# A change to a kernel

A Trainium2 kernel in raw Bass. Each change is traced through the code before it is run; then its result is given, and at the end why.

## The inputs

From the reference program:

~~~python
D_MODEL = 1024
BATCH = 1
SEQ = 256
DEPTH = 2
GRID_W = 64
CTX_LEN = 256
F32 = jnp.float32
EPS = 1e-6
HY_WIDTH = 256
POOL_WINDOWS = (2, 4, 8, 16)
POOL_WIDTH = 256
POOL_GROUP = POOL_WIDTH // len(POOL_WINDOWS)
MLA_HEADS = 8
QK_NOPE = 64
QK_ROPE = 32
V_DIM = 64
Q_LORA = 384
KV_LORA = 256
MLA_WIDTH = MLA_HEADS * V_DIM
D_MIX = HY_WIDTH + POOL_WIDTH + MLA_WIDTH
IN_WIDTH = 3 * HY_WIDTH + POOL_WIDTH + Q_LORA + KV_LORA + QK_ROPE
IN_SPLITS = (3 * HY_WIDTH,
             3 * HY_WIDTH + POOL_WIDTH,
             3 * HY_WIDTH + POOL_WIDTH + Q_LORA,
             3 * HY_WIDTH + POOL_WIDTH + Q_LORA + KV_LORA)
SM_SCALE = (QK_NOPE + QK_ROPE) ** -0.5
ROPE_THETA = 10000.0
Q_BLOCK = 128
SHORT_CONV = 3
FILT_EMB = 33
FILT_BANDS = (FILT_EMB - 1) // 2
FILT_HIDDEN = 64
DECAY_TARGET = 1e-2
FAST_DECAY_PCT = 0.3
SLOW_DECAY_PCT = 1.5
D_FF = 2816
N_EXPERTS = 8
TOP_K = 2
EXPERT_FF = 2816
N_DENSE = (DEPTH + 1) // 2
N_MOE = DEPTH // 2
~~~

The reference program's inputs, by name, type and shape:

~~~text
x: float32 [1, 256, 1024]
c: float32 [1, 1024]
ctx: float32 [1, 256, 1024]
c_ctx: float32 [1024]
norm1_g: float32 [2, 1024]
norm2_g: float32 [2, 1024]
w_ada: float32 [2, 1024, 6144]
b_ada: float32 [2, 6144]
w_in: float32 [2, 1024, 1696]
hy_short_w: float32 [2, 3, 768]
hy_short_b: float32 [2, 768]
filt_w1: float32 [2, 33, 64]
filt_b1: float32 [2, 64]
filt_freq1: float32 [2, 64]
filt_w2: float32 [2, 64, 64]
filt_b2: float32 [2, 64]
filt_freq2: float32 [2, 64]
filt_w3: float32 [2, 64, 512]
hy_bias: float32 [2, 256]
pool_w: float32 [2, 4, 64, 64]
pool_scale: float32 [2, 256]
q_norm_g: float32 [2, 384]
w_uq: float32 [2, 384, 768]
kv_norm_g: float32 [2, 256]
w_ukv: float32 [2, 256, 1024]
w_out: float32 [2, 1024, 1024]
ffn_wg: float32 [1, 1024, 2816]
ffn_wu: float32 [1, 1024, 2816]
ffn_wd: float32 [1, 2816, 1024]
moe_router: float32 [1, 1024, 8]
moe_wg: float32 [1, 8, 1024, 2816]
moe_wu: float32 [1, 8, 1024, 2816]
moe_wd: float32 [1, 8, 2816, 1024]
final_g: float32 [1024]
~~~

## The kernel

This version passes the check below. Parts that the changes do not touch are left out, as marked.

~~~python
import math
from contextlib import ExitStack
import concourse.bass as bass
import numpy as np
from concourse import mybir
F32 = mybir.dt.float32
F32R = mybir.dt.float32r
U32 = mybir.dt.uint32
I32 = mybir.dt.int32
ALU = mybir.AluOpType
ACT = mybir.ActivationFunctionType
AX = mybir.AxisListType
P = 128
D = 1024
L = 256
DEPTH = 2
KD = D // P
# ... lines 18 to 31 left out
NE = 8
FC = FF // 256
FH = 64
FE = 33
GRAN = 2048
RING = 3
FIRST_RING = 5
BEFORE = 4
XRING = 2 * RING
# ... lines 41 to 45 left out
PAR = {}
# ... lines 47 to 52 left out
def ffn_order():
    order = []
    for s in range(FC):
        order += [("gu", s, 0), ("gu", s, 1)]
        if s:
            order.append(("d", s - 1, 0))
    return order + [("d", FC - 1, 0)]
def beside():
    slots = [(None, None, None)]
    for n in range(12):
        slots += [("ada", n, 0), ("ada", n, 1)]
        if n < 8:
# ... lines 65 to 83 stand in the diff
class Steps:
    def __init__(self, table, key):
# ... lines 86 to 94 left out
def build(nc, io, table):
    with ExitStack() as ctx:
        def sb(name, shape, dt=F32):
            return ctx.enter_context(nc.sbuf_tensor(name, shape, dt))
        XT = sb("XT", [P, KD, 512])
        hT_hi = sb("hT_hi", [P, KD, 512], F32R)
        hT_lo = sb("hT_lo", [P, KD, 512], F32R)
        raw = sb("raw", [P, RING, GRAN])
        w_hi = sb("w_hi", [P, RING, GRAN], F32R)
        w_lo = sb("w_lo", [P, RING, GRAN], F32R)
# ... lines 105 to 108 left out
        ones = sb("ones", [P, P])
# ... lines 110 to 118 left out
        iota8 = sb("iota8", [P, NE])
# ... lines 120 to 135 left out
        PS = ctx.enter_context(nc.psum_tensor("PS", [P, 8, 512], F32))
        def sem(name):
# ... lines 138 to 144 stand in the diff
            loaded[f"pool {l}"] = (sem(f"pool_tables_loaded{l}"), 32)
            loaded[f"mla {l}"] = (sem(f"attention_weights_loaded{l}"), 64)
        x_hi, x_lo, x_used = sem("x_hi"), sem("x_lo"), sem("x_used")
        x_silu, x_h = sem("x_silu"), sem("x_h")
        x_turned, x_thi, x_tlo = sem("x_turned"), sem("x_turned_hi"), sem("x_turned_lo")
        x_pick, x_gather = sem("x_pick"), sem("x_gather")
        x_ghi, x_glo = sem("x_gathered_hi"), sem("x_gathered_lo")
        x_pickT, x_pickTs = sem("x_pickT"), sem("x_pickT_saved")
        x_y, x_z, x_add = sem("x_y_saved"), sem("x_spread"), sem("x_added")
        NGR = 3 * FC
        x_full = [sem(f"x_full{i}") for i in range(XRING)]
        def after(name):
            return table["count"].get(name, (None, 1))[1]
# ... lines 158 to 229 left out
        before = A(16512, P)
# ... lines 231 to 234 left out
        def x_raw(n):
            n = n % XRING
            return raw[:, n, :] if n < RING else more_raw[n - RING]
        plan = stream_plan()
        gindex = {}
        counts = {}
        for g, (kind, e, i) in enumerate(plan):
            n = counts.get((kind, e, i), 0)
            counts[(kind, e, i)] = n + 1
            gindex[(kind, e, i, n)] = g
# ... lines 245 to 251 stand in the diff
            users[p].append(g)
        whole, slot, slot_before, in_slot, splits = [], [], [], [None] * RING, 0
        for g, (kind, l, i) in enumerate(plan):
            whole.append(kind == "ada" and l == 0)
            s = None if whole[g] else splits % RING
            slot.append(s)
            slot_before.append(None if whole[g] else in_slot[s])
# ... lines 259 to 264 stand in the diff
        fpos = {x: i for i, x in enumerate(order)}
        def width(kind):
            return 4 * HB if kind == "inb" else GRAN
        def source(kind, e, i):
            return io[kind][e, i]
        blk = ctx.enter_context(nc.Block())
        side = beside()
        def turn_at(b):
            kind, n, half = side[b - 1] if b else (None, None, None)
            return n if kind == "ada" and half else None
        def filter_at(b):
            kind, n, half = side[b]
            return n if kind == "filter" else None
# ... lines 278 to 283 left out
        def _(eng):
            did = Steps(table, "pe")
            state = {"next": 0, "last": [None] * 8}
            def bank(job, b=None):
                if b is None:
# ... lines 289 to 296 left out
            def granule(g):
                eng.wait_ge(dve_done, after(f"lo {g}"))
# ... lines 299 to 303 left out
            def group(l, n, half, o):
                g = gindex[("ada", l, 2 * n + half, 0)]
                hi, lo = granule(g)
                for k in range(4):
                    kk = 4 * half + k
                    mm(o[0:4, :], cs[:, kk, 0:4], hi[:, 512 * k:512 * k + 512], start=kk == 0, stop=False)
                    i = mm(o[0:4, :], cs[:, kk, 0:4], lo[:, 512 * k:512 * k + 512], start=False, stop=kk == 7)
                i.then_inc(pe_done, 1)
                did(f"used {g}", f"ada {l} {n}")
            def plain_group(n, half):
                if half == 0:
                    eng.wait_ge(act_done, after("cpad"))
                    state["plain"] = bank(f"ada 0 {n}", {10: 4, 11: 5}.get(n))
                o = state["plain"]
                g = gindex[("ada", 0, 2 * n + half, 0)]
# ... lines 319 to 324 left out
                did(f"used {g}", f"ada 0 {n}")
# ... lines 326 to 334 left out
                i.then_inc(pe_done, 1)
                did(f"modT {l} {n}")
# ... lines 337 to 347 stand in the diff
                    eng.wait_ge(*loaded[f"hy {l}"])
                    mm(bank(f"f1 {l}", b)[0:FH, 0:L], fw1[0:FE, :], featT[0:FE, :], start=True, stop=True).then_inc(pe_done, 1)
                    did(f"f1 {l}")
                if n == 4:
                    eng.wait_ge(act_done, after(f"sin1 {l}"))
                    mm(bank(f"f2 {l}", b)[0:FH, 0:L], fw2[0:FH, :], farg[0:FH, 0, :], start=True, stop=True).then_inc(pe_done, 1)
                    did(f"f2 {l}")
                if n in (5, 6):
                    t = n - 5
                    eng.wait_ge(act_done, after(f"sin2 {l}"))
                    mm(bank(f"f3 {l} {t}", b), farg[0:FH, 1, P * t:P * t + P], fw3[0:FH, :], start=True, stop=True).then_inc(pe_done, 1)
                    did(f"f3 {l} {t}")
                if n == 7:
                    eng.wait_ge(*loaded["start"])
                    eng.wait_ge(dve_done, after(f"habs {l}"))
                    o = bank(f"fn {l}", b)
                    for ct in range(2):
                        for t in range(2):
                            i = mm(o[:, ct:ct + 1], fsc[:, t, P * ct:P * ct + P], ones[:, 0:1], start=t == 0, stop=t == 1)
                    i.then_inc(pe_done, 1)
                    did(f"fn {l}")
                if n in (8, 9):
                    ft = n - 8
                    s = slice(P * ft, P * ft + P)
                    o = bank(f"fA {l} {ft}", b)
                    for t in range(2):
                        mm(o[:, 0:L], Cf[:, t, s], hp[:, t, :], start=t == 0, stop=t == 1)
                    for t in range(2):
                        basis = Sz0[:, t, :] if ft == 0 else Sf[:, t, s]
                        i = mm(o[:, L:2 * L], basis, hm[:, t, :], start=t == 0, stop=t == 1)
                    i.then_inc(pe_done, 1)
                    did(f"fA {l} {ft}")
                if n == 10:
                    o = bank(f"fD {l}", b)
                    for t in range(2):
                        i = mm(o[:, 0:L], Cn0[:, t, :], hp[:, t, :], start=t == 0, stop=t == 1)
                    i.then_inc(pe_done, 1)
                    did(f"fD {l}")
            def norm_sum(l, w, streams):
                eng.wait_ge(dve_done, after(f"ssum {l} {w}"))
                o = bank(f"ss {l} {w}", 6 if w == 2 else None)
                for t in tiles_of(streams):
                    i = mm(o[:, t:t + 1], ssum[:, P * t:P * t + P], ones[:, 0:1], start=True, stop=True)
                i.then_inc(pe_done, 1)
                did(f"ss {l} {w}")
            def norm_spread(l, w, streams):
                o = bank(f"rs {l} {w}", 7 if w == 2 else None)
                for t in tiles_of(streams):
                    eng.wait_ge(dve_done, after(f"dg {l} {w} {t}"))
                    i = mm(o[:, P * t:P * t + P], ones[:, :], dgs[:, t, :], start=True, stop=True)
                i.then_inc(pe_done, 1)
                did(f"rs {l} {w}")
            def project_in(l, streams):
                sp = span(streams)
                g = gindex[("ina", l, 0, 0)]
                hi, lo = granule(g)
                os = [bank(f"u {l} {ct}") for ct in range(2)]
                for k in range(KD):
                    eng.wait_ge(dve_done, after(f"hT {l} 1 {k}"))
                    for ct in range(2):
                        s = slice(256 * k + P * ct, 256 * k + P * ct + P)
                        i = split3(os[ct][:, sp], hi[:, s], lo[:, s], hT_hi[:, k, sp], hT_lo[:, k, sp], k == 0, k == 7)
                        if k == 7:
                            i.then_inc(pe_done, 1)
                            did(f"u {l} {ct}", f"used {g}")
                for ct in range(2, 6):
                    g = gindex[("ina", l, ct // 2, 0)]
                    hi, lo = granule(g)
# ... lines 416 to 423 left out
                for b in range(2):
                    ts = tiles_of(streams) if b == 0 else range(NT)
                    os = {t: bank(f"B {l} {b} {t}") for t in ts}
                    for half in range(2):
                        g = gindex[("inb", l, 2 * b + half, 0)]
                        hi, lo = granule(g)
# ... lines 430 to 478 left out
            def pooling(l, streams):
# ... lines 480 to 482 left out
                eng.wait_ge(*loaded[f"pool {l}"])
# ... lines 484 to 503 left out
            def latents(l, streams):
# ... lines 505 to 533 left out
                eng.wait_ge(*loaded[f"mla {l}"])
# ... lines 535 to 614 left out
            def project_out(l, streams):
                sp = span(streams)
                for j in range(KD):
                    g = gindex[("out", l, j // 2, 0)]
                    hi, lo = granule(g)
# ... lines 620 to 629 left out
            def feed_forward():
                def gate_up(b, f, between):
# ... lines 632 to 635 left out
                    for k in range(KD):
# ... lines 637 to 640 left out
                        for j, x in enumerate(fs):
                            hi, lo = ws[j]
# ... lines 643 to 648 left out
                def down(b, s, between):
                    g = gindex[("ffn", 0, b, 0)]
                    hi, lo = granule(g)
# ... lines 652 to 665 left out
                for b, (kind, s, half) in enumerate(order):
# ... lines 667 to 677 left out
                    kind, n, half = side[b]
# ... lines 679 to 704 left out
            def route():
# ... lines 706 to 718 left out
            def rank():
                eng.wait_ge(*loaded["route"])
# ... lines 721 to 773 left out
            def expert_pass(i, par, follows):
# ... lines 775 to 778 left out
                def gate_up(s, half):
                    j = fpos[("gu", s, half)]
                    hi, lo = granule_of(j)
# ... lines 782 to 796 left out
                def down(s):
                    j = fpos[("d", s, 0)]
                    hi, lo = granule_of(j)
# ... lines 800 to 825 left out
            eng.wait_ge(*loaded["condition"])
            for l in range(DEPTH):
# ... lines 828 to 842 left out
                norm_sum(l, 2, streams)
                if l == 0:
                    plain_group(10, 1)
                norm_spread(l, 2, streams)
# ... lines 847 to 849 left out
                else:
                    route()
# ... lines 852 to 856 left out
                    eng.wait_ge(dve_done, after("plan"))
# ... lines 858 to 870 left out
        def _(eng):
# ... lines 872 to 874 left out
            def upto(g):
                while split["next"] <= min(g, NG - 1):
                    n = split["next"]
                    w = width(plan[n][0])
                    split["next"] += 1
                    if whole[n]:
                        continue
                    if slot_before[n] is not None:
                        eng.wait_ge(pe_done, after(f"used {slot_before[n]}"))
                    eng.wait_ge(raw_full[place[n]], 16 * use[n])
                    nc.scalar.copy(w_hi[:, slot[n], 0:w], raw_at(n)[:, 0:w]).then_inc(act_done, 1)
                    did(f"hi {n}")
            def condition():
                eng.wait_ge(*loaded["condition"])
# ... lines 889 to 895 left out
            def save_row(l, n):
                eng.wait_ge(pe_done, after(f"ada {l} {n}"))
                o = bank_of(f"ada {l} {n}")
# ... lines 899 to 906 left out
                did(f"row {l} {n}", f"read ada {l} {n}")
# ... lines 908 to 920 stand in the diff
                    eng.wait_ge(dve_done, after(f"arg{i} {l}"))
                    act(farg[0:FH, i - 1, :], fsc[0:FH, 0, :], ACT.Sin).then_inc(act_done, 1)
                    did(f"sin{i} {l}")
                if n in (5, 6):
                    t = n - 5
                    eng.wait_ge(dve_done, after(f"hfil {l} {t}"))
                    act(fsc[:, t, :], hfil[:, t, 0:L], ACT.Abs).then_inc(act_done, 1)
                    did()
                    if n == 6:
                        eng.wait_ge(pe_done, after(f"f3 {l} 1"))
                        for t in range(2):
                            act(farg[:, t, :], hfil[:, t, L:2 * L], ACT.Abs).then_inc(act_done, 1)
                            did(f"abs {l}")
                if n in (8, 9):
                    ft = n - 8
                    eng.wait_ge(pe_done, after(f"fA {l} {ft}"))
                    o = bank_of(f"fA {l} {ft}")
                    nc.scalar.copy(HA[:, ft, :], o[:, 0:L]).then_inc(act_done, 1)
                    did()
                    nc.scalar.copy(HBs[:, ft, :], o[:, L:2 * L]).then_inc(act_done, 1)
                    did(f"read fA {l} {ft}")
                if n == 10:
                    eng.wait_ge(pe_done, after(f"fD {l}"))
                    o = bank_of(f"fD {l}")
                    nc.scalar.copy(HD0, o[:, 0:L]).then_inc(act_done, 1)
                    did(f"read fD {l}", f"H {l}")
            def square(l, w, streams, k):
                if w == 2:
                    eng.wait_ge(dve_done, after(f"res1 {l} {k}"))
                elif l == 1:
                    eng.wait_ge(dve_done, after(f"res2 {FC - 1} {k}"))
                if k >= 2:
                    eng.wait_ge(dve_done, after(f"summed {l} {w} {k - 2}"))
                sp = span(streams)
                act(sq[:, k % 2, sp], XT[:, k, sp], ACT.Square).then_inc(act_done, 1)
                did(f"sq {l} {w} {k}")
            def deviation(l, w, streams):
                eng.wait_ge(pe_done, after(f"ss {l} {w}"))
                ts = tiles_of(streams)
                a, b = ts[0], ts[-1] + 1
                act(small[:, 8 + a:8 + b], bank_of(f"ss {l} {w}")[:, a:b], ACT.Sqrt, bias=epsb[:, 0:1],
                    scale=1.0 / D).then_inc(act_done, 1)
                did(f"std {l} {w}", f"read ss {l} {w}")
            def norm(l, w, streams):
                for k in range(KD):
                    for s in streams:
                        q = slice(256 * s, 256 * s + 256)
                        j = 3 * (w - 1)
                        shift = mod[:, l, 8 * j + k, s:s + 1]
# ... lines 970 to 977 stand in the diff
                    upto(gindex[("ina", l, 0, 0)] + (ct // 2 + 1 if ct < 5 else 4))
                    eng.wait_ge(pe_done, after(f"u {l} {ct}"))
                    o = bank_of(f"u {l} {ct}")
                    if ct == 0:
                        eng.wait_ge(dve_done, after(f"upad {l}"))
# ... lines 983 to 987 left out
                    if l == 0 and ct in (2, 4):
                        filters(0, 3 + (ct - 2) // 2)
                if l == 0:
                    filters(0, 5)
                    filters(0, 6)
                for b in range(2):
                    upto(gindex[("inb", l, 2 + b, 0)])
                    if l == 0 and b:
                        filters(0, 8)
                        filters(0, 9)
# ... lines 998 to 1002 left out
                if l == 0:
                    filters(0, 10)
# ... lines 1005 to 1078 left out
            def attention(l, streams):
                units = [(t, h) for t in tiles_of(streams) for h in range(HEADS)]
                for n, (t, h) in enumerate(units):
# ... lines 1082 to 1089 left out
                    if n == 2:
                        upto(gindex[("out", l, 2 if l else 0, 0)])
# ... lines 1092 to 1110 left out
            def project_out(l, streams):
                g = gindex[("out", l, 0, 0)]
                root_table()
                upto(g + 2)
                for k in range(KD):
                    if k >= 2 and k % 2 == 0:
                        upto(g + 2 + k // 2)
                    square(l, 2, streams, k)
                if l:
                    eng.wait_ge(*loaded["route"])
# ... lines 1121 to 1124 left out
            def feed_forward():
                for b, (kind, s, half) in enumerate(order):
# ... lines 1127 to 1133 stand in the diff
                        f = 2 * s + half
                        eng.wait_ge(pe_done, after(f"gu {f}"))
                        if f >= 2:
                            eng.wait_ge(dve_done, after(f"h {f - 2}"))
                        act(sgf[:, f % 2, :], bank_of(f"gu {f} 0"), ACT.Silu).then_inc(act_done, 1)
                        did(f"sg {f}", f"read gu {f} 0")
# ... lines 1140 to 1145 left out
                            save_row(0, 11)
                    elif s == FC - 1:
# ... lines 1148 to 1156 stand in the diff
                eng.wait_ge(x_gather, 2 * i + q + 1)
                nc.scalar.copy(hT_hi[:, 4 * q:4 * q + 4, 256 + P * par:384 + P * par],
# ... lines 1159 to 1167 left out
            def expert_pass(i, par, follows, pair):
                def high(j):
                    eng.wait_ge(x_used, NGR * i + j + 1 - RING)
                    n = NGR * par + j
                    eng.wait_ge(x_full[n % XRING], 16 * (FC * pair + n // XRING + 1))
                    nc.scalar.copy(w_hi[:, j % RING, :], x_raw(n)).then_inc(x_hi, 1)
# ... lines 1174 to 1179 left out
                if follows:
                    for j in range(RING):
                        high(j)
                    save_y(i)
                for s in range(FC):
                    if s:
                        high_turned(s - 1)
                    if s + 1 < FC:
                        for j in range(fpos[("gu", s + 1, 0)] if s else RING, fpos[("gu", s + 1, 1)] + 1):
                            high(j)
                    eng.wait_ge(x_used, NGR * i + fpos[("gu", s, 1)] + 1)
# ... lines 1191 to 1198 left out
            for l in range(DEPTH):
# ... lines 1200 to 1203 left out
                else:
                    deviation(1, 1, (0, 1))
# ... lines 1206 to 1213 left out
                deviation(l, 2, streams)
# ... lines 1215 to 1218 left out
                else:
                    for j in range(RING):
# ... lines 1221 to 1237 left out
                    eng.wait_ge(dve_done, after("plan"))
# ... lines 1239 to 1253 left out
        def _(eng):
# ... lines 1255 to 1257 left out
            def upto(g):
                while split["next"] <= min(g, NG - 1):
                    n = split["next"]
                    w = width(plan[n][0])
                    split["next"] += 1
                    if whole[n]:
                        continue
                    eng.wait_ge(act_done, after(f"hi {n}"))
                    v.tensor_tensor(w_lo[:, slot[n], 0:w], raw_at(n)[:, 0:w],
                                         w_hi[:, slot[n], 0:w].bitcast(F32), ALU.subtract).then_inc(dve_done, 1)
                    did(f"lo {n}")
            def condition():
# ... lines 1270 to 1272 left out
            def modulation():
                v.memset(small[:, :], 0.0).then_inc(dve_done, 1)
                eng.wait_ge(dve_done, did())
                v.memset(small[:, 250:251], EPS).then_inc(dve_done, 1)
                did("eps")
# ... lines 1278 to 1292 stand in the diff
                g0 = PAR["g1"][0] + KD * w
                j = 3 * w + 1
# ... lines 1295 to 1298 left out
            def bias_mod(l, n):
                eng.wait_ge(pe_done, after(f"modT {l} {n}"))
                o = bank_of(f"modT {l} {n}")
                b = PAR["bada"][0] + 4 * n
                for s in range(2):
                    q = o[:, 0:8].rearrange("p (j s) -> p j s", s=2)
                    v.tensor_tensor(mod[:, l, 4 * n:4 * n + 4, s], q[:, :, s], par[:, l, b:b + 4],
                                    ALU.add).then_inc(dve_done, 1)
                    did(f"read modT {l} {n}")
            def filters(l, n):
                if n in (3, 4):
                    i = n - 2
                    nm = f"f{i}"
                    eng.wait_ge(pe_done, after(f"{nm} {l}"))
                    o = bank_of(f"{nm} {l}")[0:FH, 0:L]
                    b, f = PAR[f"b{i}"][0], PAR[f"f{i}"][0]
                    ar, rt = fsc[0:FH, 0, :], fsc[0:FH, 1, :]
                    v.tensor_scalar(ar, o, par[0:FH, l, b:b + 1], par[0:FH, l, f:f + 1], ALU.add, ALU.mult).then_inc(dve_done, 1)
                    eng.wait_ge(dve_done, did(f"read {nm} {l}"))
                    v.tensor_scalar(rt, ar, 1 / (2 * math.pi), ROUND, ALU.mult, ALU.add).then_inc(dve_done, 1)
                    eng.wait_ge(dve_done, did())
                    v.tensor_scalar(rt, rt, ROUND, None, ALU.subtract).then_inc(dve_done, 1)
                    eng.wait_ge(dve_done, did())
                    v.scalar_tensor_tensor(out=ar, in0=rt, scalar=-TWO_PI_A, in1=ar, op0=ALU.mult, op1=ALU.add).then_inc(dve_done, 1)
                    eng.wait_ge(dve_done, did())
                    v.scalar_tensor_tensor(out=ar, in0=rt, scalar=-TWO_PI_B, in1=ar, op0=ALU.mult, op1=ALU.add).then_inc(dve_done, 1)
                    eng.wait_ge(dve_done, did())
                    v.tensor_scalar(ar, ar, 3.1415925, -3.1415925, ALU.min, ALU.max).then_inc(dve_done, 1)
                    eng.wait_ge(dve_done, did(f"arg{i} {l}"))
                if n in (5, 6):
                    eng.wait_ge(act_done, after(f"sin2 {l}"))
                    for t in (n - 5,):
                        eng.wait_ge(pe_done, after(f"f3 {l} {t}"))
                        o = bank_of(f"f3 {l} {t}")
                        v.tensor_tensor(hfil[:, t, :], o, decay[:, t, :], ALU.mult).then_inc(dve_done, 1)
                        eng.wait_ge(dve_done, did(f"read f3 {l} {t}", f"hfil {l} {t}"))
                        v.tensor_tensor(hp[:, t, :], hfil[:, t, 0:L], hfil[:, t, L:2 * L], ALU.add).then_inc(dve_done, 1)
                        did()
                        v.tensor_tensor(hm[:, t, :], hfil[:, t, 0:L], hfil[:, t, L:2 * L], ALU.subtract).then_inc(dve_done, 1)
                        did()
                if n == 6:
                    eng.wait_ge(act_done, after(f"abs {l}"))
                    for t in range(2):
                        v.tensor_tensor(fsc[:, t, :], fsc[:, t, :], farg[:, t, :], ALU.add).then_inc(dve_done, 1)
                        did(f"habs {l}")
                if n == 7:
                    eng.wait_ge(pe_done, after(f"fn {l}"))
                    o = bank_of(f"fn {l}")
                    v.reciprocal(small[:, 32:34], o[:, 0:2]).then_inc(dve_done, 1)
                    eng.wait_ge(dve_done, did(f"read fn {l}", f"rn {l}"))
            def sum_square(l, w, streams, k):
                sp = span(streams)
                eng.wait_ge(act_done, after(f"sq {l} {w} {k}"))
                if k == 0:
                    return
                if k > 1:
                    eng.wait_ge(dve_done, after(f"summed {l} {w} {k - 1}"))
                v.tensor_tensor(ssum[:, sp], sq[:, 0, sp] if k == 1 else ssum[:, sp], sq[:, k % 2, sp],
                                ALU.add).then_inc(dve_done, 1)
                did(f"summed {l} {w} {k}", f"ssum {l} {w}", *([f"summed {l} {w} 0"] if k == 1 else []))
            def spread_inverse(l, w, streams):
                ts = tiles_of(streams)
                a, b = ts[0], ts[-1] + 1
                eng.wait_ge(act_done, after(f"std {l} {w}"))
                v.reciprocal(small[:, a:b], small[:, 8 + a:8 + b]).then_inc(dve_done, 1)
                eng.wait_ge(dve_done, did())
                for t in ts:
                    v.tensor_scalar(dgs[:, t, :], ident[:, :], small[:, t:t + 1], None, ALU.mult).then_inc(dve_done, 1)
                    did(f"dg {l} {w} {t}")
            def norm(l, w, streams):
                j = 3 * (w - 1)
                rs = bank_of(f"rs {l} {w}")
# ... lines 1371 to 1378 stand in the diff
                            eng.wait_ge(pe_done, after(f"rs {l} {w}"))
                            v.scalar_tensor_tensor(out=tb[:, k, q], in0=XT[:, k, q], scalar=gsc[:, l, w - 1, k, s:s + 1],
# ... lines 1381 to 1392 left out
            def project_in(l, streams):
                for b in range(2):
                    for s in streams:
                        v.memset(upad[:, b, s, 0:1], 0.0).then_inc(dve_done, 1)
                        did()
                        v.memset(upad[:, b, s, 257:258], 0.0).then_inc(dve_done, 1)
                        did(f"upad {l}")
                a0, b0 = PAR["sw"][0], PAR["sb"][0]
                for ct in range(6):
                    upto(gindex[("ina", l, 0, 0)] + (ct // 2 + 1 if ct < 5 else 4))
                    eng.wait_ge(act_done, after(f"us {l} {ct}"))
                    for s in streams:
                        q = uc[:, ct, 256 * s:256 * s + 256]
                        u = lambda j: upad[:, ct % 2, s, j:j + 256]
# ... lines 1407 to 1419 left out
                    if l == 0 and ct in (2, 4):
                        filters(0, 3 + (ct - 2) // 2)
                if l == 0:
                    filters(0, 5)
                    filters(0, 6)
                upto(gindex[("inb", l, 2, 0)])
                if l == 0:
                    filters(0, 7)
                upto(gindex[("inb", l, 3, 0)])
            def hyena(l, streams):
# ... lines 1430 to 1468 left out
                if l == 0:
                    bias_mod(0, 4)
# ... lines 1471 to 1483 left out
            def latents(l, streams):
# ... lines 1485 to 1505 left out
                eng.wait_ge(*loaded[f"mla {l}"])
# ... lines 1507 to 1533 left out
            def attention(l, streams):
# ... lines 1535 to 1544 left out
                def finish(t):
                    eng.wait_ge(pe_done, after(f"pv {l} {t}"))
                    o = bank_of(f"pv {l} {t}")
                    n0 = units.index((t, 0))
# ... lines 1549 to 1554 left out
                for n in range(N + 2):
# ... lines 1556 to 1566 left out
                    if n == 2:
                        upto(gindex[("out", l, 2 if l else 0, 0)])
                    if n >= 2 and units[n - 2][1] == HEADS - 1:
                        finish(units[n - 2][0])
                if l == 0:
                    bias_mod(0, 8)
# ... lines 1573 to 1584 left out
            def add_gated(o, l, j, k, streams, name):
                for s in streams:
                    q = slice(256 * s, 256 * s + 256)
                    v.scalar_tensor_tensor(out=XT[:, k, q], in0=o[:, q], scalar=mod[:, l, j + k, s:s + 1],
                                           in1=XT[:, k, q], op0=ALU.mult, op1=ALU.add).then_inc(dve_done, 1)
                    did(*name)
            def project_out(l, streams):
                g = gindex[("out", l, 0, 0)]
                upto(g + 2)
                for k in range(KD):
                    if k >= 2 and k % 2 == 0:
                        upto(g + 2 + k // 2)
# ... lines 1597 to 1599 left out
                    if l == 0 and k == 1:
                        bias_mod(0, 9)
                        scales(0, 1)
                    if k:
                        sum_square(l, 2, streams, k - 1)
                sum_square(l, 2, streams, KD - 1)
# ... lines 1606 to 1608 left out
                    did("router split")
# ... lines 1610 to 1616 stand in the diff
                    def turned():
                        if n is not None:
                            bias_mod(1, n)
# ... lines 1620 to 1623 left out
                    if kind == "gu":
# ... lines 1625 to 1629 left out
                        v.tensor_tensor(hf[:, f % 2, :], bank_of(f"gu {f} 1"), sgf[:, f % 2, :], ALU.mult).then_inc(dve_done, 1)
                        did(f"h {f}", f"read gu {f} 1")
# ... lines 1632 to 1635 left out
                        if f == 1:
                            bias_mod(0, 10)
                        if f == 2:
                            bias_mod(0, 11)
                    else:
                        for k in range(KD):
                            eng.wait_ge(pe_done, after(f"down {s} {k}"))
                            if s:
                                eng.wait_ge(dve_done, after(f"res2 {s - 1} {k}"))
# ... lines 1645 to 1659 stand in the diff
                    v.tensor_tensor(w_lo[:, j, :], x_raw(j), w_hi[:, j, :].bitcast(F32), ALU.subtract).then_inc(x_lo, 1)
                eng.wait_ge(pe_done, after("logits"))
# ... lines 1662 to 1683 left out
                for tt in range(2):
                    for n in range(2):
                        v.tensor_scalar(rt[:, 48 + 8 * n:56 + 8 * n], iota8[:, :],
# ... lines 1687 to 1691 left out
                for tt in range(2):
                    v.tensor_scalar(comb[:, tt, :], iota8[:, :], small[:, 42 + 2 * tt:43 + 2 * tt],
                                         small[:, 46 + tt:47 + tt], ALU.is_equal, ALU.mult).then_inc(dve_done, 1)
                    eng.wait_ge(dve_done, did())
                    v.tensor_scalar(small[:, 228:236], iota8[:, :], small[:, 43 + 2 * tt:44 + 2 * tt],
# ... lines 1697 to 1700 left out
            def plan_passes():
# ... lines 1702 to 1715 left out
                v.tensor_copy(expert_f[:, 0:NE], iota8[:, :]).then_inc(dve_done, 1)
# ... lines 1717 to 1722 left out
                for x in range(COLS - NE):
# ... lines 1724 to 1726 left out
                    for src, dst in ((iota8[:, :], expert_f[:, NE + x:NE + x + 1]),
# ... lines 1728 to 1742 left out
                eng.wait_ge(dve_done, did("plan"))
# ... lines 1744 to 1765 left out
            def expert_pass(i, par, follows):
                def low(j):
                    eng.wait_ge(x_hi, NGR * i + j + 1)
                    v.tensor_tensor(w_lo[:, j % RING, :], x_raw(NGR * par + j),
                                    w_hi[:, j % RING, :].bitcast(F32), ALU.subtract).then_inc(x_lo, 1)
# ... lines 1771 to 1774 left out
                if follows:
                    for j in range(RING):
                        low(j)
                for s in range(FC):
                    if s:
                        low_turned(s - 1)
                    if s + 1 < FC:
                        for j in range(fpos[("gu", s + 1, 0)] if s else RING, fpos[("gu", s + 1, 1)] + 1):
# ... lines 1783 to 1794 left out
            for l in range(DEPTH):
                streams = layer_streams[l]
                if l == 0:
                    modulation()
# ... lines 1799 to 1806 stand in the diff
                latents(l, streams)
                attention(l, streams)
                project_out(l, streams)
                spread_inverse(l, 2, streams)
# ... lines 1811 to 1851 left out
            for tt in range(2):
                v.tensor_scalar(acc[:, tt, :], Xtok[:, tt, :], small[:, 36 + tt:37 + tt], None, ALU.mult).then_inc(dve_done, 1)
                eng.wait_ge(dve_done, did())
                v.tensor_tensor(acc[:, tt, :], acc[:, tt, :], fing, ALU.mult).then_inc(dve_done, 1)
# ... lines 1856 to 1861 stand in the diff
                if b is not None and whole[b]:
                    eng.wait_ge(pe_done, after(f"used {b}"))
                elif b is not None:
                    eng.wait_ge(dve_done, after(f"lo {b}"))
                eng.dma_start(raw_at(g)[:, 0:w], source(kind, e, i)).then_inc(raw_full[place[g]], 16)
            def expert_stream(i, par, pair, expert):
                for j in range(NGR):
                    n = NGR * par + j
# ... lines 1870 to 1876 stand in the diff
                        "a p n -> (a p) n")
                    eng.dma_start(x_raw(n), src).then_inc(x_full[n % XRING], 16)
            expert_stream(0, 0, 0, None)
            eng.wait_ge(dve_done, after("plan"))
# ... lines 1881 to 1887 left out
            stored = loaded["stored"][0]
# ... lines 1889 to 1893 left out
        def _(eng):
            def load(name, *pairs):
                s = loaded[name][0]
                for dst, src in pairs:
                    eng.dma_start(dst, src).then_inc(s, 16)
                assert loaded[name][1] == 16 * len(pairs)
# ... lines 1900 to 1911 stand in the diff
                eng.wait_ge(act_done, after(f"abs {l}"))
# ... lines 1913 to 1920 left out
            load("route", (router, io["router"]), (iota, io["iota"]), (before, io["before"]), (fing, io["fing"]))
def lay(inputs):
    f = lambda n: np.asarray(inputs[n])
    c = np.ascontiguousarray
    io = {}
    io["x"] = c(np.concatenate([f("ctx")[0], f("x")[0]], axis=0).T.reshape(KD, P, 512).transpose(1, 0, 2))
    io["cvec"] = c(np.stack([f("c_ctx"), f("c")[0]], axis=-1).reshape(KD, P, 2).transpose(1, 0, 2))
    io["ada"] = c(f("w_ada").reshape(DEPTH, 2, 4, P, 12, 512).transpose(0, 4, 1, 3, 2, 5).reshape(DEPTH, 24, P, GRAN))
    w_in = f("w_in")
    io["ina"] = c(w_in[:, :, :3 * HY].reshape(DEPTH, KD, P, 3, 256).transpose(0, 3, 2, 1, 4).reshape(DEPTH, 3, P, GRAN))
# ... lines 1931 to 1934 left out
    def swiglu(wg, wu, wd):
        n = wg.shape[0]
        out = np.empty((n, 3 * FC, P, GRAN), wg.dtype)
        gu = out.reshape(n, 3 * FC, P, 4, 2, 256)
        g6, u6 = (w.reshape(n, 2, 4, P, FC, 256) for w in (wg, wu))
        d5 = wd.reshape(n, FC, 2, P, D)
        for i, (kind, s, half) in enumerate(ffn_order()):
            if kind == "gu":
                gu[:, i, :, :, 0, :] = g6[:, half, :, :, s, :].transpose(0, 2, 1, 3)
                gu[:, i, :, :, 1, :] = u6[:, half, :, :, s, :].transpose(0, 2, 1, 3)
# ... lines 1945 to 1947 left out
    ffn = np.empty((1, 3 * FC, P, GRAN), np.float32)
    g5, u5 = (f(w)[0].reshape(KD, P, 2 * FC, P) for w in ("ffn_wg", "ffn_wu"))
    d4 = f("ffn_wd")[0].reshape(FC, 2, P, D)
    for i, (kind, s, half) in enumerate(ffn_order()):
        if kind == "gu":
            both = np.stack([g5[:, :, 2 * s + half], u5[:, :, 2 * s + half]], axis=2)
            ffn[0, i] = both.transpose(1, 0, 2, 3).reshape(P, GRAN)
        else:
            ffn[0, i] = d4[s].transpose(1, 0, 2).reshape(P, GRAN)
    io["ffn"] = ffn
# ... lines 1958 to 1960 left out
    def put(name, a):
        lo, hi = PAR[name]
        par[:a.shape[-1], :, lo:hi] = a.reshape(DEPTH, hi - lo, a.shape[-1]).transpose(2, 0, 1)
# ... lines 1964 to 2007 left out
    for g, win in enumerate(WINDOWS):
        for i in range(L):
            lo, hi = max(i - win // 2, 0), min(i + win // 2, L)
# ... lines 2011 to 2032 left out
    data = lay(inputs)
# ... lines 2034 to 2036 left out
        io = {k: nc.dram_tensor(f"in_{k}", v.shape, F32, kind="ExternalInput").ap() for k, v in data.items()}
# ... lines 2038 to 2042 left out
~~~

## The check

Each version is built for the chip and then run in the instruction-level simulator with its race detector on. The run must end, and the outputs must be finite and agree with the reference within bounds. A version can fail by a data race, a semaphore race, a deadlock, NaN or inf, wrong values, a read of memory that it has not written, or a refusal by the build. The simulator fills memory that was never written with NaN and refuses most reads of bytes that still belong to an earlier tile. The race detector takes semaphore waits and drains, with what follows from them, as order. Queue order serves between TensorE's matmuls and transposes, except in the row-tile case below; on another engine it does not order a compute instruction's write after an earlier compute instruction's read, whatever the distance. It also counts as data races, when nothing orders them, two engines on one PSUM bank and 32-partition quadrant, reads included; two matmuls from different row tiles of one tiling mode into one bank and quadrant; and two Pool instructions in which different Q7 cores both read or both write the same 16 partitions, the cores being counted from each operand's start partition. A wait on an engine's compute instruction covers its earlier compute instructions. Most reads of SBUF or PSUM bytes last written under another tensor's name are refused, padding included.

## Change 1, to the kernel above

~~~diff
--- before.py
+++ after.py
@@ -65,19 +65,22 @@
             slots.append(("filter", n + 3, 0))
     return slots + [(None, None, None)] * (3 * FC - len(slots))
 def stream_plan():
-    plan = [("ada", 0, i) for i in range(2 * BEFORE)]
+    plan = [("ada", 0, i) for i in range(2 * BEFORE - 2)]
     for l in range(DEPTH):
-        plan += [("ina", l, i) for i in range(3)]
+        plan.append(("ina", l, 0))
+        if l == 0:
+            plan += [("ada", 0, i) for i in range(2 * BEFORE - 2, 2 * BEFORE)]
+        plan += [("ina", l, i) for i in range(1, 3)]
         plan += [("inb", l, i) for i in range(4)]
         if l == 0:
             plan += [("ada", 0, i) for i in range(2 * BEFORE, 20)]
         plan += [("out", l, i) for i in range(4)]
         if l == 0:
-            plan += [("ada", 0, i) for i in range(20, 23)]
+            plan += [("ffn", 0, b) for b in range(2)]
+            plan += [("ada", 0, i) for i in range(20, 24)]
             for b, (kind, n, half) in enumerate(beside()):
-                plan.append(("ffn", 0, b))
-                if b == 1:
-                    plan.append(("ada", 0, 23))
+                if b >= 2:
+                    plan.append(("ffn", 0, b))
                 if kind == "ada":
                     plan.append(("ada", 1, 2 * n + half))
     return plan
@@ -138,7 +141,7 @@
             return ctx.enter_context(nc.semaphore(name))
         pe_done, act_done, dve_done = sem("pe_done"), sem("act_done"), sem("dve_done")
         raw_full = [sem(f"raw_full{i}") for i in range(FIRST_RING)]
-        loaded = {"condition": (sem("condition_loaded"), 48), "start": (sem("start_loaded"), 16 * 8), "route": (sem("route_tables_loaded"), 64),
+        loaded = {"condition": (sem("condition_loaded"), 48), "start": (sem("start_loaded"), 64), "x": (sem("x_loaded"), 64), "route": (sem("route_tables_loaded"), 64),
                 "stored": (sem("stored"), 32)}
         for l in range(DEPTH):
             loaded[f"hy {l}"] = (sem(f"hyena_tables_loaded{l}"), 32)
@@ -245,7 +248,7 @@
         NG = len(plan)
         place, use, before_it, users = [], [], [], [[] for _ in range(FIRST_RING)]
         for g in range(NG):
-            p = g % (FIRST_RING if g < 2 * BEFORE else RING)
+            p = g % FIRST_RING if g < 2 * FIRST_RING else (g - 2 * FIRST_RING) % RING
             place.append(p)
             use.append(len(users[p]) + 1)
             before_it.append(users[p][-1] if users[p] else None)
@@ -259,6 +262,9 @@
             if not whole[g]:
                 in_slot[s] = g
                 splits += 1
+        split_order = [g for g in range(NG) if not whole[g]]
+        def ahead(g, n):
+            return split_order[min(split_order.index(g) + n, len(split_order) - 1)]
         def raw_at(g):
             return raw[:, place[g], :] if place[g] < RING else first_raw[place[g] - RING]
         order = ffn_order()
@@ -337,11 +343,13 @@
             def modulation():
                 for n in range(BEFORE):
                     plain(n)
+                    if n == 1:
+                        norm_sum(0, 1, (0, 1))
+                    if n == 2:
+                        norm_spread(0, 1, (0, 1))
                     if n:
                         turn(0, n - 1)
-                norm_sum(0, 1, (0, 1))
                 turn(0, BEFORE - 1)
-                norm_spread(0, 1, (0, 1))
             def filters(l, n):
                 b = 7 if l else None
                 if n == 3:
@@ -908,13 +916,15 @@
             def modulation():
                 condition()
                 root_table()
-                eng.wait_ge(*loaded["start"])
+                eng.wait_ge(*loaded["x"])
+                for k in range(KD):
+                    square(0, 1, (0, 1), k)
                 for n in range(BEFORE):
-                    for k in range(2 * n, 2 * n + 2):
-                        square(0, 1, (0, 1), k)
                     save_row(0, n)
-                    upto(2 * BEFORE - 1 + n)
-                deviation(0, 1, (0, 1))
+                    if n == 1:
+                        deviation(0, 1, (0, 1))
+                    if n == 2:
+                        upto(gindex[("ina", 0, 0, 0)])
             def filters(l, n):
                 if n in (3, 4):
                     i = n - 2
@@ -970,8 +980,8 @@
                         eng.wait_ge(dve_done, after(f"t {l} {w} {k} {s}"))
                         act(hT_hi[:, k, q], tb[:, k, q], ACT.Identity, bias=shift).then_inc(act_done, 1)
                         did(f"hThi {l} {w} {k}")
-                    if k == 3 and (l, w) == (0, 2):
-                        upto(gindex[("ffn", 0, 0, 0)] + 2)
+                    if k == 3 and (l, w) == (1, 1):
+                        upto(gindex[("ina", 1, 1, 0)])
             def project_in(l, streams):
                 sp = span(streams)
                 for ct in range(6):
@@ -1127,7 +1137,7 @@
                     n = turn_at(b)
                     if n is not None:
                         save_row(1, n)
-                    upto(gindex[("ffn", 0, b, 0)] + 2)
+                    upto(ahead(gindex[("ffn", 0, b, 0)], 2))
                     if b and filter_at(b - 1) is not None:
                         filters(1, filter_at(b - 1))
                     if kind == "gu":
@@ -1148,9 +1158,8 @@
                         root_table()
                         for k in range(KD):
                             square(1, 1, (0, 1), k)
-                upto(gindex[("ina", 1, 1, 0)])
             def first_high(j):
-                eng.wait_ge(pe_done, after(f"used {NG - RING + j}"))
+                eng.wait_ge(pe_done, after(f"used {in_slot[j]}"))
                 eng.wait_ge(x_full[j], 16)
                 nc.scalar.copy(w_hi[:, j, :], x_raw(j)).then_inc(x_hi, 1)
             def gathered(i, par, q):
@@ -1278,15 +1287,14 @@
                 v.memset(cpad[:, :, :], 0.0).then_inc(dve_done, 1)
                 did("zero")
                 condition()
+                for k in range(KD):
+                    sum_square(0, 1, (0, 1), k)
                 eng.wait_ge(*loaded["start"])
+                spread_inverse(0, 1, (0, 1))
                 for n in range(BEFORE):
-                    for k in range(2 * n, 2 * n + 2):
-                        sum_square(0, 1, (0, 1), k)
-                    if n:
-                        bias_mod(0, n - 1)
-                    upto(2 * BEFORE - 1 + n)
-                spread_inverse(0, 1, (0, 1))
-                bias_mod(0, BEFORE - 1)
+                    bias_mod(0, n)
+                    if n == 1:
+                        upto(gindex[("ina", 0, 0, 0)])
                 scales(0, 0)
             def scales(l, w):
                 eng.wait_ge(dve_done, did.count)
@@ -1371,8 +1379,10 @@
                 eng.wait_ge(dve_done, after(f"gs {l} {w - 1}"))
                 for n in range(KD + 1):
                     k = n
-                    if k == 4 and (l, w) == (0, 2):
-                        upto(gindex[("ffn", 0, 0, 0)] + 2)
+                    if k == 1 and (l, w) == (1, 1):
+                        bias_mod(1, 11)
+                    if k == 4 and (l, w) == (1, 1):
+                        upto(gindex[("ina", 1, 1, 0)])
                     if k < KD:
                         for s in streams:
                             q = slice(256 * s, 256 * s + 256)
@@ -1610,7 +1620,7 @@
             def feed_forward():
                 for b, (kind, s, half) in enumerate(order):
                     g = gindex[("ffn", 0, b, 0)]
-                    upto(g + (2 if kind == "gu" else 1))
+                    upto(ahead(g, 2 if kind == "gu" else 1))
                     if kind == "gu" and b and filter_at(b - 1) is not None:
                         filters(1, filter_at(b - 1))
                     n = turn_at(b)
@@ -1645,15 +1655,14 @@
                             add_gated(bank_of(f"down {s} {k}"), 0, 40, k, (0, 1),
                                       (f"read down {s} {k}", f"res2 {s} {k}"))
                             if k == 1:
-                                upto(g + 2)
+                                upto(ahead(g, 2))
                             if k == 3:
                                 turned()
+                            if k == 4 and filter_at(b - 1) is not None:
+                                filters(1, filter_at(b - 1))
                             if s == FC - 1 and k:
                                 sum_square(1, 1, (0, 1), k - 1)
-                        if filter_at(b - 1) is not None:
-                            filters(1, filter_at(b - 1))
                 sum_square(1, 1, (0, 1), KD - 1)
-                upto(gindex[("ina", 1, 1, 0)])
             def choose():
                 for j in range(RING):
                     eng.wait_ge(x_hi, j + 1)
@@ -1799,8 +1808,6 @@
                 else:
                     spread_inverse(1, 1, (0, 1))
                 norm(l, 1, (0, 1))
-                if l:
-                    bias_mod(1, 11)
                 project_in(l, streams)
                 hyena(l, streams)
                 pooling(l, streams)
@@ -1856,6 +1863,8 @@
                 eng.wait_ge(dve_done, did(f"out {tt}"))
         @blk.sync
         def _(eng):
+            for j in range(4):
+                eng.dma_start(XT[:, 2 * j:2 * j + 2, :], io["x"][:, 2 * j:2 * j + 2, :]).then_inc(loaded["x"][0], 16)
             for g, (kind, e, i) in enumerate(plan):
                 w = width(kind)
                 b = before_it[g]
@@ -1870,7 +1879,7 @@
                     if not isinstance(i, int) or j >= XRING:
                         eng.wait_ge(x_lo, NGR * i + j + 1 - XRING)
                     elif j < RING:
-                        eng.wait_ge(dve_done, after(f"lo {NG - RING + (j - NG) % RING}"))
+                        eng.wait_ge(dve_done, after(f"lo {users[j][-1]}"))
                     else:
                         eng.wait_ge(dve_done, after("projected 1"))
                     src = io["moe"][0, j] if expert is None else io["moe"][bass.ds(expert, 1), j].rearrange(
@@ -1900,12 +1909,12 @@
             load("condition", (cvec[:, :, :], io["cvec"]), (sel[:, :], io["sel"]),
                  (sel4[:, :], io["sel4"]))
             load("start", (par[:, :, :], io["par"]), (ident[:, :], io["ident"]), (ones[:, :], io["ones"]),
-                 (iota8[:, :], io["iota8"]), *((XT[:, 2 * j:2 * j + 2, :], io["x"][:, 2 * j:2 * j + 2, :]) for j in range(4)))
+                 (iota8[:, :], io["iota8"]))
             for l in range(DEPTH):
                 if l:
                     eng.wait_ge(dve_done, after("projected 0"))
                 if l == 0:
-                    eng.wait_ge(pe_done, after(f"used {2 * BEFORE - 2}"))
+                    eng.wait_ge(pe_done, after(f"used {gindex[('ada', 0, 2 * BEFORE - 2, 0)]}"))
                 load(f"hy {l}", (hyc, io["hyc"]), (fw, io["fw"][l]))
                 eng.wait_ge(pe_done, after(f"fD {l}"))
                 eng.wait_ge(dve_done, after(f"habs {l}"))
~~~

### Trace

1. The hunks, in order.
- `stream_plan`: six ada granules, then `ina 0`, then `ada 6, 7`, then `ina 1, 2`. Also `ffn 0, 1` come before `ada 20..23`.
- `loaded`: "start" falls to 64, and a new "x" semaphore of 64.
- `place`: ring of five for g < 10, then `(g - 10) % 3`.
- `ahead`: steps along the split granules only.
- PE `modulation`: `norm_sum` after `plain(1)`, `norm_spread` after `plain(2)`.
- ACT `modulation`: waits on "x" instead of "start"; all squares come first; the split goes up to `ina 0`.
- ACT `norm`: `upto` moves to (1, 1). The feed-forward `upto` uses `ahead`. `first_high` waits through `in_slot`.
- DVE `modulation`: sums move before the "start" wait; `spread_inverse` comes early. DVE `norm`: `bias_mod(1, 11)` and `upto` move in. Feed-forward filters move to k == 4.
- Sync queue: loads XT itself; the expert stream waits on `users[j][-1]`.
- Pool queue: "start" loses x; the hy wait is re-indexed.

2. Semaphore totals. "start" now has par, ident, ones and iota8: 4 * 16 = 64, as declared, and `load` asserts it. "x" has four DMAs: 64. Both agree, and each is waited for only at its full count, which the Trainium skill's DMA page requires before data counts as landed.

3. XT readers. ACT waits `eng.wait_ge(*loaded["x"])` before `square(0, 1, (0, 1), k)`. DVE `norm` reads XT after waiting for `rs 0 1`, which descends from those squares. This closes for XT.

4. Who reads the four "start" tables early? ident is read in `spread_inverse`, after DVE's `eng.wait_ge(*loaded["start"])`. par is read in `bias_mod` and `scales`, also after it. ones is read on PE, in `norm_sum`: `mm(o[:, t:t + 1], ssum[...], ones[:, 0:1], ...)`. Its only printed wait is `eng.wait_ge(dve_done, after(f"ssum {l} {w}"))`, besides what `bank` does.

5. Does the ssum wait still imply that ones has landed? Before the change DVE ran `eng.wait_ge(*loaded["start"])` and then `sum_square`, so ssum implied start. Now the eight `sum_square` calls come first: they wait on `sq 0 1 k` from ACT, and ACT waits on "x" there, no longer on "start". In the printed lines PE waits on "condition", then on cpad in `plain_group`, and DVE calls `condition()` first. The first printed PE wait on "start" is in `filters` at n == 7, long after.

6. Could queue order help? "condition" and "start" are issued from the same Pool queue, but the Trainium skill's DMA page says that two DMAs through one engine or queue are not ordered and that only the completion semaphore is. So at n == 1, `norm_sum(0, 1, (0, 1))` reads `ones[:, 0:1]` against the DMA writing ones with nothing between. The hidden parts of `plain_group` and the hidden lines 828 to 842 could contain a wait; none is printed. `norm_spread` at n == 2 is safe, because `dg 0 1 t` follows DVE's start wait.

7. `deviation` on ACT reads epsb. It waits for `ss 0 1`, which follows ssum, and DVE's eps memset is earlier on that chain. Closed.

8. Order of the early PE jobs. `norm_sum` after `plain(1)` needs the squares and sums; ACT does the squares before `save_row(0, 0)`, and DVE does the sums before its "start" wait. `norm_spread` after `plain(2)` needs `std`, and ACT runs `deviation` after `save_row(0, 1)`. No cycle forms there.

9. The new plan numbers: ada 0..5 are g 0..5, `ina 0` is 6, `ada 6, 7` are 7 and 8, `ina 1` is 9, `ina 2` is 10, `inb 0` is 11. Does the unchanged `upto(gindex[("ina", l, 0, 0)] + (ct // 2 + 1 if ct < 5 else 4))` still reach what PE needs? For l = 0:
- ct 0 and 1: upto(7). Granule 7 is whole and is skipped.
- ct 2: upto(8). Granule 8 is whole and is skipped.
- ct 4: upto(9). ct 5: upto(10).

PE at ct = 2 takes `g = gindex[("ina", l, ct // 2, 0)]` = 9 and calls `granule(9)`, which waits for `lo 9`.

10. Who issues `hi 9`? ACT's earlier calls reach only 6 in `modulation`, and the `norm` call is limited to (1, 1). At ct = 2 ACT skips 8, then runs `eng.wait_ge(pe_done, after("u 0 2"))`. PE cannot produce `u 0 2` without `lo 9`; DVE at ct = 2 waits on `us 0 2` from ACT. ACT waits on PE, PE on DVE's `lo 9`, and that on ACT's `hi 9`, which stands at ct = 4. On the printed lines this is a cycle on every schedule, met in the first layer's input projection.

11. Places of the extra ring: g 8 and g 9 now sit in places 3 and 4, while the hy load waits for g 7 (`ada 6`). Whether `first_raw` shares bytes with hyc or fw is in left-out lines, so no finding is drawn.

12. Remaining places. `first_high` waits `in_slot[j]`, the last user of slot j, and the raw reload waits on the last `lo` in place j; both close. `out` + 4 and + 5 are now `ffn 0, 1`: their slots need `used` of out 1 and out 2, which PE gives by j = 5, while ACT and DVE ask at k = 4 and 6. In norm (1, 1), ACT splits `ina 1 1` after k = 3, and DVE follows before its k = 4 work; no circle shows. The filter at k == 4 needs PE's filter job from the slot before; the PE side is left out.

13. Weighing. Two faults stand. The unordered read of ones by the first `norm_sum` comes during modulation, well before `project_in`; it rests on the absence of a PE "start" wait in the printed lines. The circle at ct = 2 is also certain but is reached later in the run. With the race detector on, the read of ones should be met first, so a data race is the forecast, with the hang as the next outcome if an unseen line orders ones.

Verdict before the run: it fails with a data race (chance of passing: 3 in 100).

### Result

The version read memory that it had not written, or went out of bounds.

~~~text
RuntimeError: Attempt to read data for sbuf tensor ones (id: 16) accessed memory that's uninitialized
~~~

## Trying a fix

Steps 5 and 6 found this: tensor `ones` (id 16) is read uninitialized by the first `norm_sum`, since `ssum` no longer implies "start". PE needs that wait there. Step 10's ring over `hi 9` is mended too, by counting the projection's look-ahead in split granules.

~~~diff
--- before.py
+++ after.py
@@ -345,4 +345,5 @@
                     plain(n)
                     if n == 1:
+                        eng.wait_ge(*loaded["start"])
                         norm_sum(0, 1, (0, 1))
                     if n == 2:
@@ -986,5 +987,5 @@
                 sp = span(streams)
                 for ct in range(6):
-                    upto(gindex[("ina", l, 0, 0)] + (ct // 2 + 1 if ct < 5 else 4))
+                    upto(ahead(gindex[("ina", l, 0, 0)], ct // 2 + 1 if ct < 5 else 4))
                     eng.wait_ge(pe_done, after(f"u {l} {ct}"))
                     o = bank_of(f"u {l} {ct}")
@@ -1410,5 +1411,5 @@
                 a0, b0 = PAR["sw"][0], PAR["sb"][0]
                 for ct in range(6):
-                    upto(gindex[("ina", l, 0, 0)] + (ct // 2 + 1 if ct < 5 else 4))
+                    upto(ahead(gindex[("ina", l, 0, 0)], ct // 2 + 1 if ct < 5 else 4))
                     eng.wait_ge(act_done, after(f"us {l} {ct}"))
                     for s in streams:
~~~

PE reads `ones` only after all 64 counts of "start", whose loads wait on nothing from PE. With `ahead`, ACT and DVE split granule 9 at ct 0, 10 at ct 2, 11 at ct 4 and 12 at ct 5, each after its slot is freed. Layer 1 keeps its numbers. The remaining risk is a left-out line that reads a start table early, or one that depends on the old plan or on the bytes of `first_raw`. Chance of passing: 77 in 100.

The patched version failed with a data race.

~~~text
RaceCondition: Single-core race (core 0)
WRITE(arena) without proper synchronization with prior op READ(arena) which is DVE instruction #68, but this WRITE is only synchronized with DVE instructions through #67.
Prior Instruction I-8882 : DVE TensorTensor wait:S[act_done]>=35 out=[dt.float32r@w_lo_set+2048:[[6144, 128], [1, 2048]]] in=[dt.float32@arena_set+6144:[[20352, 128], [1, 2048]], dt.float32@w_hi_set+2048:[[6144, 128], [1, 2048]]] op=AluOpType.subtract  update:S[dve_done]++1
[cut]
~~~

### A second try, on top of the first

The run is past the `ones` read and ACT's `hi 9`, so both first cures held; a hidden fault shows. DVE #68 reads 2048 columns at `arena` 6144 into `w_lo` slot 1. That fits `lo 9`: `ina 1` has split slot 1 and, by the changed `place` line, place 4 in `first_raw`. The WRITE, whose instruction is cut, covers DVE only through #67, likely the last `upad` memset just before `lo 9`. It is likely a projection buffer such as `uc`, written at ct 0 behind ACT's `upad` wait. Before the change only g 3 and 4 used these places. One cure is to keep the arena free of the plan's granules again after modulation. Placing g 5 to 9 in the three `raw` places does this for every arena writer, and also takes `ada 7` out of place 3, which the `hy` load's wait does not cover.

~~~diff
--- before.py
+++ after.py
@@ -249,5 +249,5 @@
         place, use, before_it, users = [], [], [], [[] for _ in range(FIRST_RING)]
         for g in range(NG):
-            p = g % FIRST_RING if g < 2 * FIRST_RING else (g - 2 * FIRST_RING) % RING
+            p = g if g < FIRST_RING else (g - 1) % RING
             place.append(p)
             use.append(len(users[p]) + 1)
~~~

Granules 5 to 9 get places 1, 2, 0, 1, 2, and from 10 on every place is as before. Their reloads wait on the last users 1, 2, 0, 5 and 6, and those of 10, 11 and 12 on 7, 8 and 9. All are consumed earlier without the new load, so no ring forms. `use` and `before_it` follow from the same line. The remaining risk is another race in left-out lines of layer 0 or of the moved feed-forward work. Chance of passing: 77 in 100.

The patched version passed the check.

The run confirms the two patches together, in the simulator and not on a chip. They cure both faults and the circle. The first patch alone got past the read of `ones` and past `hi 9`; its wait and its look-ahead were not tried apart, and the place line was not tried without them. The second try guessed at left-out lines: the cut writer, and that `uc` shares the arena bytes. The place line gives up the change's use of the two `first_raw` places for g 8 and 9. If the cut write is DVE's own to `uc`, a DVE wait on `lo 9` before it would order that write.

## Why change 1 failed

Before the change DVE waited for "start" ahead of its sums, so the wait for ssum carried that order to PE. By the Trainium skill's DMA page only the full completion count shows that data has landed, so PE's wait for "condition" says nothing about the "start" loads behind it on the same queue; a chip could be harmed by this read too.

The second fault is a write to bytes that `lo 9` reads, ordered only after the DVE instruction before it. The writer is cut from the message. An ACT write behind the `upad` wait would fit as well, and so would a DVE write that comes after ACT's; whether a chip would be harmed is not shown. In the DVE case the check's rule applies, that queue order on an engine other than TensorE does not order a write after an earlier read: it knows its own engine only as far as ACT had waited for it, which is short of `lo 9`. Before the change `ina 1` was g 9 too, but in place 0, in `raw`, so no split of `project_in` read the arena.

The trace in hindsight. Steps 4 to 6 reached the first cause. Step 13 went wrong: "the read of ones should be met first, so a data race is the forecast". It assumed, without a check, that the detector would report the missing order before the simulator noticed that the bytes were unwritten. ones is filled by one load and has no earlier contents in the printed code, so a read that precedes that load meets unwritten memory, which the check refuses by itself.

The circle of steps 9 and 10 recounts correctly, but no version met it: the read stopped the failing one first, and the first try already mended it.

Step 11 stood at the second fault. It put g 9 in place 4 and asked about hyc and fw alone, then drew no finding. The buffers that the projection itself writes, where the cut write most likely falls, were the further question, and step 12 took up reloads and deadlocks in the remaining places but not other writes that may share their bytes.

To carry over. When a semaphore wait is moved later or split on one engine, list the other engines that relied on it through a chain and check each operand they read; a first read of a table loaded only once can then fail as an unwritten read rather than as a race. When a ring's extra places are used for longer, check every later writer that may share their bytes, the reading engine's own writes included.
